# A change to a kernel

A Trainium2 kernel in Tile for eight cores. Each change is traced through the code before it is run; then its result is given, and at the end why.

## The inputs

From the reference program:

~~~python
D_MODEL = 2048
BATCH = 1
SEQ = 256
DEPTH = 1
N_META = 16
EPS = 1e-6
HEAD_DIM = 64
N_Q_HEADS = 16
N_KV_HEADS = 2
GROUP = N_Q_HEADS // N_KV_HEADS
WINDOW = 128
BLOCK = 128
Q_DIM = N_Q_HEADS * HEAD_DIM
KV_DIM = N_KV_HEADS * HEAD_DIM
LRU_WIDTH = 1024
LRU_BLOCKS = 16
LRU_BW = LRU_WIDTH // LRU_BLOCKS
CONV_W = 4
LRU_C = 8.0
IN_DIM = Q_DIM + 2 * KV_DIM + 2 * LRU_WIDTH
MIX_DIM = Q_DIM + LRU_WIDTH
PEER_HEADS = 8
N_KEYS = 128
N_EXPERTS = N_KEYS * N_KEYS
PEER_TOPK = 16
PEER_DK = 256
PEER_DK_HALF = PEER_DK // 2
PEER_CHUNK = 128
kernel_name = "hymba_swa_rglru_peer_block"
_drawn_inputs = setup_float32
def setup_float32(seed: int = 0) -> dict:
    key = jax.random.key(0)
    ks = jax.random.split(key, 24)
    f32 = jnp.float32
    def nrm(k, shape, scale):
        return jax.random.normal(k, shape, f32) * scale
    def gain(k, shape):
        return 1.0 + 0.02 * jax.random.normal(k, shape, f32)
    u_a = jax.random.uniform(ks[10], (DEPTH, LRU_WIDTH), f32, 0.9, 0.999)
    sig_l = u_a ** (1.0 / LRU_C)
    lru_lambda = jnp.log(sig_l) - jnp.log1p(-sig_l)
    return {
        "x": jax.random.normal(ks[0], (BATCH, SEQ, D_MODEL), f32),
        "meta_tokens": nrm(ks[1], (N_META, D_MODEL), 1.0),
        "norm_mix_g": gain(ks[2], (DEPTH, D_MODEL)),
        "w_in": nrm(ks[3], (DEPTH, D_MODEL, IN_DIM), D_MODEL ** -0.5),
        "b_in": nrm(ks[4], (DEPTH, IN_DIM), 0.02),
        "sinks": nrm(ks[5], (DEPTH, N_Q_HEADS), 0.5),
        "conv_w": nrm(ks[6], (DEPTH, CONV_W, LRU_WIDTH), CONV_W ** -0.5),
        "conv_b": nrm(ks[7], (DEPTH, LRU_WIDTH), 0.02),
        "w_r": nrm(ks[8], (DEPTH, LRU_BLOCKS, LRU_BW, LRU_BW), LRU_BW ** -0.5),
        "b_r": nrm(ks[9], (DEPTH, LRU_BLOCKS, LRU_BW), 0.02),
        "w_i": nrm(ks[11], (DEPTH, LRU_BLOCKS, LRU_BW, LRU_BW), LRU_BW ** -0.5),
        "b_i": nrm(ks[12], (DEPTH, LRU_BLOCKS, LRU_BW), 0.02),
        "lru_lambda": lru_lambda,
        "gn_attn_g": gain(ks[13], (DEPTH, Q_DIM)),
        "gn_lru_g": gain(ks[14], (DEPTH, LRU_WIDTH)),
        "w_out": nrm(ks[15], (DEPTH, MIX_DIM, D_MODEL), MIX_DIM ** -0.5),
        "norm_ffn_g": gain(ks[16], (DEPTH, D_MODEL)),
        "peer_wq": nrm(ks[17], (DEPTH, D_MODEL, PEER_HEADS * PEER_DK), D_MODEL ** -0.5),
        "peer_sub_keys": nrm(ks[18], (DEPTH, PEER_HEADS, 2, N_KEYS, PEER_DK_HALF), PEER_DK_HALF ** -0.5),
        "peer_u": nrm(ks[19], (DEPTH, N_EXPERTS, D_MODEL), D_MODEL ** -0.5),
        "peer_v": nrm(ks[20], (DEPTH, N_EXPERTS, D_MODEL), 0.5),
        "final_norm_g": gain(ks[21], (D_MODEL,)),
    }
def setup_float32(seed=0):
    import zlib
    import numpy as np
    out = dict(_drawn_inputs(seed))
    spreads = {}
    factors = {'sinks': 7.096, 'b_r': 5.897, 'b_i': 4.55, 'final_norm_g': 2.764}
    for name, (base, spread) in spreads.items():
        noise = np.random.default_rng([zlib.crc32(name.encode()), seed]).standard_normal(out[name].shape)
        drawn = base * np.exp(spread * noise) if base else spread * noise
        out[name] = __import__('jax').numpy.asarray(drawn.astype(out[name].dtype))
    for name, factor in factors.items():
        out[name] = (out[name] * factor).astype(out[name].dtype)
    return out
def setup_inputs():
    return {k: jnp.asarray(v).astype(jnp.bfloat16) for k, v in setup_float32(0).items()}
~~~

## The kernel

This version passes the check below.

~~~python
import concourse.bass as bass
import concourse.tile as tile
from concourse import mybir
from concourse.masks import make_identity
AL = ("core_a", "core_b", "hbm")
BF = mybir.dt.bfloat16
F32 = mybir.dt.float32
U32 = mybir.dt.uint32
ALU = mybir.AluOpType
ACT = mybir.ActivationFunctionType
AX = mybir.AxisListType
ET = mybir.EngineType
GROUPS = [list(range(8))]
EPS = 1e-6
NEG = -1e30
LNEXP = "natural_log_exp_and_others"
def input_shard_spec():
    return {
        "conv_w": (None, None, AL),
        "conv_b": (None, AL),
        "w_r": (None, AL, None, None),
        "w_i": (None, AL, None, None),
        "b_r": (None, AL, None),
        "b_i": (None, AL, None),
        "lru_lambda": (None, AL),
        "gn_attn_g": (None, AL),
        "gn_lru_g": (None, AL),
        "sinks": (None, AL),
        "norm_ffn_g": (None, AL),
        "w_out": (None, None, AL),
        "peer_wq": (None, None, AL),
        "peer_sub_keys": (None, AL, None, None, None),
        "peer_u": (None, AL, None),
        "peer_v": (None, AL, None),
    }
def kernel(tc, ins, outs):
    with tc.manual_schedule(engines={ET.PE, ET.Activation, ET.DVE, ET.SP, ET.Pool}):
        body(tc, ins, outs)
def body(tc, ins, outs):
    nc = tc.nc
    V, S, G, PE, SY = nc.vector, nc.scalar, nc.gpsimd, nc.tensor, nc.sync
    out = outs[0]
    def exch(dst, src, **pat):
        with tc.collective(replica_groups=GROUPS, shared_outs=[dst], sems=1) as cc:
            (recv,) = cc.sems
            cc.remote_dma_broadcast_einops(dst, src, remote_sem=recv, **pat)
            cc.wait_inc(recv, 16, acquire=[dst])
    const = tc.alloc_tile_pool(name="const", bufs=1)
    ut = tc.alloc_tile_pool(name="ut", bufs=1)
    ov = tc.alloc_tile_pool(name="ov", bufs=1)
    urp = tc.alloc_tile_pool(name="urp", bufs=1)
    mid = tc.alloc_tile_pool(name="mid", bufs=1)
    dram = tc.alloc_tile_pool(name="dram", bufs=1, space=bass.MemoryType.DRAM)
    psum = tc.alloc_tile_pool(name="psum", bufs=1, space=bass.MemoryType.PSUM)
    def mm():
        return psum.tile([128, 512], F32, name="mm", tag="mm", bufs=5)
    def tp():
        return psum.tile([128, 1024], BF, name="tp", tag="tp", bufs=3)
    xa = tc.alloc_tile_pool(name="xa", bufs=1)
    x, meta = ins["x"], ins["meta_tokens"]
    w_in, b_in = ins["w_in"], ins["b_in"]
    xt = [xa.tile([128, 2048], BF, name="xt%d" % i, tag="xs", bufs=3) for i in range(2)]
    mt = xa.tile([16, 2048], BF, name="mt")
    mt8 = xa.tile([128, 256], BF, name="mt8")
    vrA = xa.tile([16, 128], BF, name="vrA")
    vrB = xa.tile([11, 128], BF, name="vrB")
    V.memset(vrB[:], 0.0)
    vrC = xa.tile([4, 128], BF, name="vrC")
    wtmp = xa.tile([128, 2, 64], BF, name="wtmp")
    sinkb = const.tile([128, 2], BF, name="sinkb")
    S.dma_start(out=vrA[:], in_=ins["norm_mix_g"][0, :].rearrange("(k p) -> k p", p=128))
    SY.dma_start(out=mt[:], in_=meta[:, :])
    for i in range(2):
        SY.dma_start(out=xt[i][:], in_=x[0, i * 128:(i + 1) * 128, :])
    pidS = SY.partition_id()
    pidG = G.partition_id()
    p64 = (pidS // 4) * 64
    g64 = (pidG // 4) * 64
    idb = const.tile([128, 128], BF, name="idb")
    make_identity(nc, idb[:])
    S.dma_start(out=vrB[3:7, :], in_=ins["conv_w"][0, :, :])
    S.dma_start(out=vrB[7:8, :], in_=ins["conv_b"][0:1, :])
    S.dma_start(out=mt8[:], in_=meta.rearrange("r (c f) -> (r c) f", c=8))
    G.dma_start(out=vrB[8:9, :], in_=ins["b_r"].rearrange("a b c -> a (b c)"))
    G.dma_start(out=vrB[9:10, :], in_=ins["b_i"].rearrange("a b c -> a (b c)"))
    G.dma_start(out=vrB[10:11, :], in_=ins["lru_lambda"][0:1, :])
    G.dma_start(out=vrB[0:1, :], in_=b_in[0:1, bass.ds(pidG * 128 + 1280, 128)])
    for hh in range(2):
        G.dma_start(out=vrB[1 + hh:2 + hh, 0:64], in_=b_in[0:1, bass.ds(pidG * 128 + hh * 64, 64)])
    for j, nm in enumerate(("w_r", "w_i")):
        G.dma_start(out=wtmp[:, j, :], in_=ins[nm][0, :, :, :].rearrange("b c d -> (b c) d"))
    wi = [xa.tile([128, 16, n], BF, name="wi%d" % c) for c, n in enumerate((128, 128, 128, 0, 128)) if n]
    wv = w_in[0, :, :].rearrange("(k p) c -> p k c", p=128)
    SY.dma_start(out=wi[0][:], in_=wv[:, :, bass.ds(pidS * 128 + 1280, 128)])
    SY.dma_start(out=wi[1][:], in_=wv[:, :, bass.ds(pidS * 128, 128)])
    vrD = xa.tile([2, 128], BF, name="vrD")
    for hh in range(2):
        SY.dma_start(out=vrD[0:1, hh * 64:hh * 64 + 64], in_=b_in[0:1, bass.ds(p64 + 1024 + 128 * hh, 64)])
    SY.dma_start(out=vrD[1:2, :], in_=b_in[0:1, bass.ds(pidS * 128 + 2304, 128)])
    SY.dma_start(out=wi[2][:, :, 0:64], in_=wv[:, :, bass.ds(p64 + 1024, 64)])
    SY.dma_start(out=wi[2][:, :, 64:128], in_=wv[:, :, bass.ds(p64 + 1152, 64)])
    SY.dma_start(out=wi[3][:], in_=wv[:, :, bass.ds(pidS * 128 + 2304, 128)])
    idf = const.tile([128, 128], F32, name="idf")
    V.tensor_copy(idf[:], idb[:])
    ones = const.tile([128, 128], F32, name="ones")
    V.memset(ones[:], 1.0)
    onesb = const.tile([128, 1], BF, name="onesb")
    V.memset(onesb[:], 1.0)
    epsc = const.tile([128, 1], F32, name="epsc")
    V.memset(epsc[:], EPS)
    nc.scalar.preload_act_table_set(LNEXP)
    wbd = const.tile([128, 2, 128], BF, name="wbd")
    V.memset(wbd[:], 0.0)
    m8 = const.tile([128, 16], F32, name="m8")
    G.memset(m8[:], 1.0)
    G.affine_select(out=m8[:], in_=m8[:], compare_op=ALU.is_ge, fill=0.0, base=0, pattern=[[-8, 16]],
                    channel_multiplier=1)
    G.affine_select(out=m8[:], in_=m8[:], compare_op=ALU.is_ge, fill=0.0, base=7, pattern=[[8, 16]],
                    channel_multiplier=-1)
    vn = xa.tile([128, 3, 64], BF, name="vn")
    G.memset(vn[:, 0, :], 0.0)
    maskS = const.tile([128, 2, 418], BF, name="maskS")
    G.memset(maskS[:], 0.0)
    for h in range(2):
        G.affine_select(out=maskS[:, h, 17:145], in_=maskS[:, h, 17:145], compare_op=ALU.is_ge, fill=NEG,
                        base=0, pattern=[[-1, 128]], channel_multiplier=1)
        G.affine_select(out=maskS[:, h, 162:290], in_=maskS[:, h, 162:290], compare_op=ALU.is_gt, fill=NEG,
                        base=0, pattern=[[1, 128]], channel_multiplier=-1)
        G.affine_select(out=maskS[:, h, 290:418], in_=maskS[:, h, 290:418], compare_op=ALU.is_ge, fill=NEG,
                        base=0, pattern=[[-1, 128]], channel_multiplier=1)
    iota = const.tile([128, 128], BF, name="iota")
    G.iota(iota[:], pattern=[[1, 128]], base=0, channel_multiplier=0, allow_small_or_imprecise_dtypes=True)
    emi = xa.tile([128, 128], mybir.dt.int32, name="emi")
    G.iota(emi[:], pattern=[[1, 128]], base=128, channel_multiplier=-1)
    sel = const.tile([128, 8, 128], BF, name="sel")
    G.memset(sel[:], 0.0)
    G.dma_start(out=sinkb[:], in_=ins["sinks"][0, :].partition_broadcast(128))
    G.dma_start(out=vrC[0:1, :], in_=ins["gn_attn_g"][0:1, :])
    G.dma_start(out=vrC[1:2, :], in_=ins["gn_lru_g"][0:1, :])
    G.dma_start(out=vrC[2:4, :], in_=ins["norm_ffn_g"][0, :].rearrange("(k p) -> k p", p=128))
    wps = mm()
    for _ in range(26):
        PE.matmul(wps[:, 0:128], lhsT=idb[:], rhs=idb[:], start=True, stop=True)
    def transposed(rows, n, nm):
        t = tp()
        PE.transpose(t[:, 0:n], rows[:], idb[0:n, 0:n])
        v = const.tile([128, n], F32, name=nm)
        V.tensor_copy(v[:], t[:, 0:n])
        return v
    gA = transposed(vrA, 16, "gA")
    hT = xa.tile([128, 16, 272], BF, name="hT")
    t = tp()
    for k in range(16):
        PE.transpose(t[:, 16 * k:16 * k + 16], mt[:, k * 128:k * 128 + 128], idb[0:16, 0:16])
    V.tensor_tensor(out=hT[:, :, 0:16], in0=t[:, 0:256].rearrange("p (k r) -> p k r", k=16),
                    in1=gA[:].unsqueeze(2).to_broadcast([128, 16, 16]), op=ALU.mult)
    sq = xa.tile([128, 2048], BF, name="sq", tag="xs", bufs=3)
    ss = xa.tile([128, 3], F32, name="ss")
    S.activation(sq[:], xt[0][:], ACT.Square, accum_out=ss[:, 0:1])
    S.activation(sq[:], xt[1][:], ACT.Square, accum_out=ss[:, 1:2])
    S.activation(sq[:, 0:256], mt8[:], ACT.Square, accum_out=ss[:, 2:3])
    m8s = xa.tile([128, 16], F32, name="m8s")
    dgx = xa.tile([128, 2, 128], F32, name="dgx")
    for gk in range(4):
        if gk == 2:
            V.tensor_scalar(out=dgx[:, 0, :], in0=idf[:], scalar1=ss[:, 0:1], scalar2=None, op0=ALU.mult)
        if gk == 3:
            V.tensor_scalar(out=dgx[:, 1, :], in0=idf[:], scalar1=ss[:, 1:2], scalar2=None, op0=ALU.mult)
            V.tensor_scalar(out=m8s[:], in0=m8[:], scalar1=ss[:, 2:3], scalar2=None, op0=ALU.mult)
        t = tp()
        for i in range(2):
            for kk in range(4):
                k = gk * 4 + kk
                PE.transpose(t[:, kk * 256 + i * 128:kk * 256 + i * 128 + 128], xt[i][:, k * 128:k * 128 + 128], idb[:])
        for kk in range(4):
            k = gk * 4 + kk
            src = t[:, kk * 256:kk * 256 + 256]
            V.tensor_scalar(out=hT[:, k, 16:272], in0=src, scalar1=gA[:, k:k + 1], scalar2=None, op0=ALU.mult)
    def proj(w, m, ks=range(16), p=None):
        p = p or mm()
        for k in ks:
            PE.matmul(p[:m, 0:272], lhsT=w[:, k, 0:m], rhs=hT[:, k, :], start=(k == 0), stop=(k == 15))
        return p
    pxb = proj(wi[0], 128, range(10))
    psb = mm()
    PE.matmul(psb[:, 0:16], lhsT=ones[:], rhs=m8s[:], start=True, stop=True)
    for i in range(2):
        PE.matmul(psb[:, 16 + i * 128:144 + i * 128], lhsT=ones[:], rhs=dgx[:, i, :], start=True, stop=True)
    proj(wi[0], 128, range(10, 16), pxb)
    rsd = xa.tile([128, 272], F32, name="rsd")
    S.activation(rsd[:], psb[:, 0:272], ACT.Ln, bias=epsc[:], scale=1.0 / 2048)
    S.activation(rsd[:], rsd[:], ACT.Exp, scale=-0.5)
    vB = transposed(vrB, 11, "vB")
    for b in range(2):
        V.tensor_copy(wbd[b * 64:b * 64 + 64, :, b * 64:b * 64 + 64], wtmp[b * 64:b * 64 + 64, :, :])
    uT = [ut.tile([128, 16, 128], BF, name="uT%d" % e, offset=4096 * e) for e in range(16)]
    uraw = {}
    def gate_on(ld, pe):
        tc.add_manual_dep(ld.ins, pe.ins.name, mybir.DependencyInfo(
            mybir.DependencyClass.Sync, mybir.DependencyReason.DATA), reason="paced load")
    def uload(*es, on=None):
        for e in es:
            if 4 <= e < 7:
                uraw[e] = xa.tile([128, 2048], BF, name="urx%d" % e, tag="xs", bufs=3)
            else:
                uraw[e] = urp.tile([128, 2048], BF, name="ur", tag="ur", bufs=4)
            ld = SY.dma_start(out=uraw[e][:], in_=ins["peer_u"][0, e * 128:(e + 1) * 128, :])
            if on is not None:
                gate_on(ld, on)
    nfill = [0]
    after = {0: 7, 1: 8, 2: 9, 3: 10, 7: 11, 8: 12, 9: 13, 10: 14, 11: 15}
    def fill(engs):
        for c_ in engs:
            e, half = divmod(nfill[0], 2)
            if e >= 16:
                return
            nfill[0] += 1
            t = tp()
            for c in range(8):
                k = half * 8 + c
                PE.transpose(t[:, c * 128:c * 128 + 128], uraw[e][:, k * 128:k * 128 + 128], idb[:])
            dst = uT[e][:, half * 8:half * 8 + 8, :]
            src = t[:].rearrange("p (c x) -> p c x", c=8)
            if c_ == "S":
                S.copy(dst, src)
            elif c_ == "G":
                G.tensor_copy(dst, src)
            else:
                V.tensor_copy(dst, src)
            if half and e in after:
                uload(after[e])
    uload(0, 1)
    wo = ov.tile([128, 16, 256], BF, name="wo", offset=8320)
    SY.dma_start(out=wo[:], in_=ins["w_out"][0, :, :].rearrange("(k p) c -> p k c", p=128))
    uload(2)
    xsl = mid.tile([128, 2, 256], BF, name="xsl")
    SY.dma_start(out=xsl[:], in_=x[0, :, bass.ds(pidS * 256, 256)].rearrange("(i p) c -> p i c", p=128))
    uload(3)
    wq = mid.tile([128, 16, 256], BF, name="wq")
    SY.dma_start(out=wq[:], in_=ins["peer_wq"][0, :, :].rearrange("(k p) c -> p k c", p=128))
    sk = mid.tile([128, 2, 128], BF, name="sk")
    SY.dma_start(out=sk[:], in_=ins["peer_sub_keys"][0, 0, :, :, :].rearrange("a k d -> k a d"))
    lw = lambda nm, w=272, dt=F32: xa.tile([128, w], dt, name=nm)
    lam = vB[:, 10:11]
    la = const.tile([128, 4], F32, name="la")
    S.activation(la[:, 0:1], lam, ACT.Abs)
    S.activation(la[:, 0:1], la[:, 0:1], ACT.Exp, scale=-1.0)
    S.activation(la[:, 0:1], la[:, 0:1], ACT.Ln, bias=1.0)
    G.tensor_scalar(out=la[:, 1:2], in0=lam, scalar1=0.0, scalar2=None, op0=ALU.min)
    G.tensor_sub(la[:, 1:2], la[:, 1:2], la[:, 0:1])
    G.tensor_scalar(out=la[:, 2:3], in0=la[:, 1:2], scalar1=4.0, scalar2=None, op0=ALU.mult)
    G.tensor_scalar(out=la[:, 3:4], in0=la[:, 1:2], scalar1=-4.0, scalar2=None, op0=ALU.mult)
    hb = const.tile([128, 2], F32, name="hb")
    G.tensor_scalar(out=hb[:], in0=vB[:, 8:10], scalar1=0.5, scalar2=None, op0=ALU.mult)
    qb = const.tile([128, 2], F32, name="qb")
    G.tensor_scalar(out=qb[:], in0=vB[:, 1:3], scalar1=0.125, scalar2=None, op0=ALU.mult)
    nc.scalar.preload_act_table_set("exp_and_others")
    xb = lw("xb", 275)
    V.memset(xb[:, 0:3], 0.0)
    V.tensor_tensor(out=xb[:, 3:275], in0=pxb[:, 0:272], in1=rsd[:], op=ALU.mult)
    V.tensor_scalar(out=xb[:, 3:275], in0=xb[:, 3:275], scalar1=vB[:, 0:1], scalar2=None, op0=ALU.add)
    xc = lw("xc")
    V.tensor_scalar(out=xc[:], in0=xb[:, 0:272], scalar1=vB[:, 3:4], scalar2=vB[:, 7:8], op0=ALU.mult, op1=ALU.add)
    xcb = lw("xcb", 272, BF)
    for tap, dst in ((1, xc), (2, xc), (3, xcb), (3, xc)):
        V.scalar_tensor_tensor(out=dst[:], in0=xb[:, tap:tap + 272], scalar=vB[:, 3 + tap:4 + tap], in1=xc[:],
                               op0=ALU.mult, op1=ALU.add)
    pq = mm()
    for h in range(2):
        for k in range(16):
            PE.matmul(pq[0:64, h * 256:h * 256 + 256], lhsT=wi[1][:, k, h * 64:h * 64 + 64], rhs=hT[:, k, 16:272],
                      start=(k == 0), stop=(k == 15))
    pkv = proj(wi[2], 128)
    qf = xa.tile([64, 2, 256], F32, name="qf")
    V.tensor_tensor(out=qf[:], in0=pq[0:64, :].rearrange("p (h t) -> p h t", h=2),
                    in1=rsd[0:64, 16:272].unsqueeze(1).to_broadcast([64, 2, 256]), op=ALU.mult)
    V.tensor_scalar(out=emi[:], in0=emi[:], scalar1=15, scalar2=None, op0=ALU.bitwise_and)
    emf = const.tile([128, 128], F32, name="emf")
    V.tensor_scalar(out=emf[:], in0=emi[:], scalar1=0.0, scalar2=None, op0=ALU.is_equal)
    for g in range(8):
        G.tensor_copy(sel[:, g, :].rearrange("p (j d) -> p j d", d=8)[:, :, g:g + 1], emf[:, 0:16].unsqueeze(2))
    same = const.tile([128, 128], F32, name="same")
    G.tensor_copy(same[:].rearrange("p (j d) -> p j d", d=8), m8[:].unsqueeze(2).to_broadcast([128, 16, 8]))
    qT = xa.tile([64, 2, 256], BF, name="qT")
    for h in range(2):
        S.activation(qT[:, h, :], qf[:, h, :], ACT.Identity, bias=qb[0:64, h:h + 1], scale=0.125)
    vD = transposed(vrD, 2, "vD")
    th = []
    for j in range(2):
        p = mm()
        PE.matmul(p[:, 0:272], lhsT=wbd[:, j, :], rhs=xcb[:], start=True, stop=True)
        t = lw("th%d" % j)
        S.activation(t[:], p[:, 0:272], ACT.Tanh, bias=hb[:, j:j + 1], scale=0.5)
        th.append(t)
    av, tz = lw("av"), lw("tz")
    S.activation(av[:], th[0][:], ACT.Exp, bias=la[:, 2:3], scale=la[:, 2:3])
    S.activation(tz[:], th[0][:], ACT.Tanh, bias=la[:, 3:4], scale=la[:, 3:4])
    m2, bx = lw("m2"), lw("bx")
    S.activation(m2[:], av[:], ACT.Square)
    nc.scalar.preload_act_table_set(LNEXP)
    kf = lw("kf")
    kvT = xa.tile([128, 272], BF, name="kvT")
    V.tensor_tensor(out=kf[:], in0=pkv[:, 0:272], in1=rsd[:], op=ALU.mult)
    V.tensor_scalar(out=kvT[:], in0=kf[:], scalar1=vD[:, 0:1], scalar2=None, op0=ALU.add)
    pg = proj(wi[3], 128)
    vC = transposed(vrC, 4, "vC")
    V.scalar_tensor_tensor(out=m2[:], in0=m2[:], scalar=1.0, in1=tz[:], op0=ALU.add, op1=ALU.mult)
    V.tensor_scalar(out=m2[:], in0=m2[:], scalar1=1e-18, scalar2=None, op0=ALU.max)
    ga, gi = lw("ga", 256), lw("gi", 256)
    V.tensor_tensor(out=ga[:], in0=pg[:, 16:272], in1=rsd[:, 16:272], op=ALU.mult)
    V.tensor_scalar(out=ga[:], in0=ga[:], scalar1=vD[:, 1:2], scalar2=None, op0=ALU.add)
    S.activation(m2[:], m2[:], ACT.Ln)
    S.activation(m2[:], m2[:], ACT.Exp, scale=0.5)
    S.activation(gi[:], ga[:], ACT.Square)
    for h in range(2):
        for c in (16, 161):
            G.tensor_copy(maskS[:, h, c:c + 1], sinkb[:, h:h + 1])
    t = tp()
    for c, (a, n) in enumerate(((0, 16), (16, 128), (144, 128))):
        PE.transpose(t[0:n, c * 64:c * 64 + 64], kvT[64:128, a:a + n], idb[64:128, 64:128])
    nh = [(0, 0), (0, 1), (1, 0), (1, 1)]
    ps, st, pr, pT = [], [], [], []
    for n, h in nh:
        p = mm()
        w = 145 + 128 * n
        PE.matmul(p[:, 0:w], lhsT=idb[:], rhs=maskS[:, h, 145 * n:145 * n + w], start=True, stop=False)
        q_ = qT[:, h, n * 128:n * 128 + 128]
        PE.matmul(p[:, 0:16], lhsT=q_, rhs=kvT[0:64, 0:16], start=False, stop=False)
        PE.matmul(p[:, 17:w], lhsT=q_, rhs=kvT[0:64, 16:w - 1], start=False, stop=True)
        ps.append(p)
    V.tensor_copy(vn[0:16, 0, :], t[0:16, 0:64])
    V.tensor_copy(vn[:, 1:3, :], t[:, 64:192].rearrange("p (c d) -> p c d", c=2))
    V.scalar_tensor_tensor(out=bx[:], in0=th[1][:], scalar=1.0, in1=xc[:], op0=ALU.add, op1=ALU.mult)
    for a, (n, h) in enumerate(nh):
        w = 145 + 128 * n
        st.append(xa.tile([128, 3], F32, name="st%d" % a))
        pr.append(xa.tile([128, 273], BF, name="pr%d" % a))
        V.reduce_max(out=st[a][:, 0:1], in_=ps[a][:, 0:w], axis=AX.X, negate=True)
        S.activation(pr[a][:, 0:w], ps[a][:, 0:w], ACT.Exp, bias=st[a][:, 0:1], accum_out=st[a][:, 1:2])
    hs = lw("hs")
    def soft(a):
        n, h = nh[a]
        w = 145 + 128 * n
        V.reciprocal(st[a][:, 2:3], st[a][:, 1:2])
        V.tensor_scalar(out=pr[a][:, 0:w], in0=pr[a][:, 0:w], scalar1=st[a][:, 2:3], scalar2=None, op0=ALU.mult)
        t = tp()
        chunks = ((0, 17), (17, 128), (145, 128))[:2 + n]
        for c, (o, w) in enumerate(chunks):
            PE.transpose(t[0:w, c * 128:c * 128 + 128], pr[a][:, o:o + w], idb[:])
        pt = xa.tile([128, 3, 128], BF, name="pT%d" % a)
        pT.append((pt, t))
    def pcopy(a):
        n, h = nh[a]
        pt, t = pT[a]
        S.copy(pt[0:17, 0, :], t[0:17, 0:128])
        V.tensor_copy(pt[:, 1:2 + n, :], t[:, 128:256 + 128 * n].rearrange("p (c q) -> p c q", q=128))
    soft(0)
    soft(1)
    V.tensor_scalar(out=gi[:], in0=gi[:], scalar1=-2.0 * 0.7978845608028654 * 0.044715,
                    scalar2=-2.0 * 0.7978845608028654, op0=ALU.mult, op1=ALU.add)
    V.scalar_tensor_tensor(out=bx[:], in0=bx[:], scalar=0.5, in1=m2[:], op0=ALU.mult, op1=ALU.mult)
    soft(2)
    pcopy(0)
    pcopy(1)
    soft(3)
    V.tensor_tensor_scan(out=hs[:], data0=av[:], data1=bx[:], initial=0.0, op0=ALU.mult, op1=ALU.add)
    pcopy(2)
    V.tensor_mul(gi[:], gi[:], ga[:])
    pcopy(3)
    V.tensor_scalar(out=gi[:], in0=gi[:], scalar1=80.0, scalar2=None, op0=ALU.min)
    S.activation(gi[:], gi[:], ACT.Exp)
    S.activation(gi[:], gi[:], ACT.Ln, bias=1.0)
    po = [mm(), mm()]
    for a, (n, h) in enumerate(nh):
        chunks = (17, 128, 128)[:2 + n]
        for c, w in enumerate(chunks):
            PE.matmul(po[n][64 * h:64 * h + 64, 0:128], lhsT=vn[0:w, c, :], rhs=pT[a][0][0:w, c, :],
                      start=(c == 0), stop=(c == len(chunks) - 1))
    msgA = mid.tile([128, 130], F32, name="msgA")
    msgL = mid.tile([128, 130], F32, name="msgL")
    oA = ov.tile([128, 8, 130], F32, name="oA", offset=0)
    oL = ov.tile([128, 8, 130], F32, name="oL", offset=4160)
    osq = xa.tile([128, 2, 256], BF, name="osq")
    pss = mm()
    def ssq(j, msg):
        for i in range(2):
            c = j * 2 + i
            pe = PE.matmul(pss[:, c:c + 1], lhsT=osq[:, j, i * 128:i * 128 + 128], rhs=onesb[:], start=True,
                           stop=True)
        V.tensor_copy(msg[:, 128:130], pss[:, 2 * j:2 * j + 2])
        return pe
    mA = msgA[:].bitcast(BF)
    V.tensor_scalar(out=mA[:, 0:128], in0=po[0][:, 0:128], scalar1=vC[:, 0:1], scalar2=None, op0=ALU.mult)
    S.activation(osq[:, 0, 128:256], po[1][:, 0:128], ACT.Square)
    S.activation(osq[:, 0, 0:128], po[0][:, 0:128], ACT.Square)
    S.activation(gi[:], gi[:], ACT.Exp, scale=-1.0)
    V.tensor_scalar(out=mA[:, 128:256], in0=po[1][:, 0:128], scalar1=vC[:, 0:1], scalar2=None, op0=ALU.mult)
    gh = lw("gh", 256)
    V.tensor_mul(gh[:], ga[:], hs[:, 16:272])
    ssq(0, msgA)
    ol = lw("ol", 256)
    V.tensor_mul(ol[:], gi[:], gh[:])
    S.activation(osq[:, 1, :], ol[:], ACT.Square)
    V.tensor_scalar(out=msgL[:].bitcast(BF)[:, 0:256], in0=ol[:], scalar1=vC[:, 1:2], scalar2=None, op0=ALU.mult)
    uload(4, 5, 6, on=ssq(1, msgL))
    with tc.collective(replica_groups=GROUPS, shared_outs=[oA[:], oL[:]], sems=2) as cc:
        for sem, o, m in zip(cc.sems, (oA, oL), (msgA, msgL)):
            cc.remote_dma_broadcast_einops(o[:], m[:], remote_sem=sem, repeat="R p f -> S p R f")
        for sem, o in zip(cc.sems, (oA, oL)):
            cc.wait_inc(sem, 16, acquire=[o[:]])
    fill("VSVS")
    rs = mid.tile([128, 4], F32, name="rs")
    h1 = mid.tile([128, 2, 256], F32, name="h1")
    msg2 = mid.tile([128, 258], F32, name="msg2")
    hgF = mid.tile([128, 8, 258], F32, name="hgA")
    hgA = hgF[:].bitcast(BF)
    hsq = mid.tile([128, 256], F32, name="hsq")
    def rsqrt(dst, src, n):
        S.activation(dst, src, ACT.Ln, bias=epsc[0:dst.shape[0], :], scale=1.0 / n)
        S.activation(dst, dst, ACT.Exp, scale=-0.5)
    def half(j, o):
        V.reduce_sum(out=rs[:, 2 * j:2 * j + 2], in_=o[:, :, 128:130].rearrange("p r c -> p c r"), axis=AX.X)
        rsqrt(rs[:, 2 * j:2 * j + 2], rs[:, 2 * j:2 * j + 2], 1024)
        ob = o[:].bitcast(BF)
        for i in range(2):
            p = mm()
            for r in range(8):
                PE.matmul(p[:, 0:256], lhsT=ob[:, r, i * 128:i * 128 + 128], rhs=wo[:, j * 8 + r, :],
                          start=(r == 0), stop=(r == 7))
            V.scalar_tensor_tensor(out=h1[:, i, :], in0=p[:, 0:256], scalar=rs[:, 2 * j + i:2 * j + i + 1],
                                   in1=(xsl if j == 0 else h1)[:, i, :], op0=ALU.mult, op1=ALU.add)
    half(0, oA)
    half(1, oL)
    pt2 = [mm(), mm()]
    for i in range(2):
        S.activation(hsq[:], h1[:, i, :], ACT.Square, accum_out=msg2[:, 256 + i:257 + i])
        for b in range(2):
            PE.transpose(pt2[b][:, i * 128:i * 128 + 128], h1[:, i, b * 128:b * 128 + 128], idf[:])
    m2b = msg2[:].bitcast(BF)
    V.tensor_scalar(out=m2b[:, 0:256], in0=pt2[0][:, 0:256], scalar1=vC[:, 2:3], scalar2=None, op0=ALU.mult)
    S.mul(m2b[:, 256:512], pt2[1][:, 0:256], vC[:, 3:4])
    exch(hgF[:], msg2[:], repeat="R p f -> S p R f")
    fill("VSVSVSVSVS")
    xa.release()
    late = tc.alloc_tile_pool(name="late", bufs=1, reuse_waits="tile")
    t = tp()
    for a in range(2):
        PE.transpose(t[:, a * 128:a * 128 + 128], sk[:, a, :], idb[:])
    kTs = late.tile([128, 2, 128], BF, name="kTs")
    V.tensor_copy(kTs[:], t[:, 0:256].rearrange("p (a k) -> p a k", a=2))
    rs2 = late.tile([128, 2], F32, name="rs2")
    V.reduce_sum(out=rs2[:], in_=hgF[:, :, 256:258].rearrange("p r c -> p c r"), axis=AX.X)
    rsqrt(rs2[:], rs2[:], 2048)
    dg = late.tile([128, 2, 128], F32, name="dg")
    for i in range(2):
        V.tensor_scalar(out=dg[:, i, :], in0=idf[:], scalar1=rs2[:, i:i + 1], scalar2=None, op0=ALU.mult)
    qp = late.tile([128, 2, 2, 256], BF, name="qp")
    for a in range(2):
        p = mm()
        for k in range(16):
            PE.matmul(p[:, 0:256], lhsT=wq[:, k, a * 128:a * 128 + 128],
                      rhs=hgA[:, k // 2, (k % 2) * 256:(k % 2) * 256 + 256], start=(k == 0), stop=(k == 15))
        S.copy(qp[:, 0, a, :], p[:, 0:256])
        V.tensor_tensor(out=qp[:, 1, a, :], in0=p[:, 0:256], in1=qp[:, 0, a, :], op=ALU.subtract)
    prb = mm()
    for i in range(2):
        PE.matmul(prb[:, i * 128:i * 128 + 128], lhsT=ones[:], rhs=dg[:, i, :], start=True, stop=True)
    rsb = late.tile([128, 256], F32, name="rsb")
    S.copy(rsb[:], prb[:, 0:256])
    sc = []
    for i in range(2):
        p = mm()
        for a in range(2):
            for l in range(2):
                PE.matmul(p[:, a * 128:a * 128 + 128], lhsT=qp[:, l, a, i * 128:i * 128 + 128], rhs=kTs[:, a, :],
                          start=(l == 0), stop=(l == 1))
        s_ = late.tile([128, 2, 128], F32, name="sc%d" % i)
        S.copy(s_[:], p[:, 0:256].rearrange("p (a k) -> p a k", a=2))
        sc.append(s_)
    W = [None] * 16
    acs = [None] * 16
    pu = [None] * 16
    last = [None]
    def umm(e):
        pu[e] = mm()
        for k in range(16):
            last[0] = PE.matmul(pu[e][:, 0:256], lhsT=uT[e][:, k, :],
                      rhs=hgA[:, k // 2, (k % 2) * 256:(k % 2) * 256 + 256], start=(k == 0), stop=(k == 15))
    def uac(*es):
        for e in es:
            acs[e] = late.tile([128, 256], F32, name="ac", tag="ac", bufs=8)
            V.tensor_mul(acs[e][:], pu[e][:, 0:256], rsb[:])
            W[e] = ut.tile([128, 256], BF, name="W%d" % e, offset=4096 * e)
    def gelu(*es):
        for e in es:
            S.activation(W[e][:], acs[e][:], ACT.Gelu_apprx_tanh)
    def top16(val, idx, src, scr):
        V.max(out=val[:, 0:8], in_=src)
        V.max_index(idx[:, 0:8], val[:, 0:8], src)
        V.match_replace(out=scr, in_to_replace=val[:, 0:8], in_values=src, imm_value=-3.0e38)
        V.max(out=val[:, 8:16], in_=scr)
        V.max_index(idx[:, 8:16], val[:, 8:16], scr)
    tk = [{} for _ in range(2)]
    def topk(i):
        d = tk[i]
        lt = lambda nm, shp, dt: late.tile(shp, dt, name="%s%d" % (nm, i))
        s2 = lt("s2", [128, 256], F32)
        tv, ti = lt("tv", [128, 2, 16], F32), lt("ti", [128, 2, 16], U32)
        for a in range(2):
            top16(tv[:, a, :], ti[:, a, :], sc[i][:, a, :], s2[:, a * 128:a * 128 + 128])
        d["tif"] = lt("tif", [128, 2, 16], BF)
        V.tensor_copy(d["tif"][:], ti[:])
        yield
        cand = lt("cand", [128, 16, 16], F32)
        V.tensor_tensor(out=cand[:], in0=tv[:, 0, :].unsqueeze(2).to_broadcast([128, 16, 16]),
                        in1=tv[:, 1, :].unsqueeze(1).to_broadcast([128, 16, 16]), op=ALU.add)
        bv, bi = lt("bv", [128, 16], F32), lt("bi", [128, 16], U32)
        top16(bv[:], bi[:], cand[:].rearrange("p a b -> p (a b)"), s2[:])
        d["sm"] = sm = lt("sm", [128, 4], F32)
        V.tensor_scalar(out=sm[:, 0:1], in0=bv[:, 0:1], scalar1=rs2[:, i:i + 1], scalar2=-1.0,
                        op0=ALU.mult, op1=ALU.mult)
        d["we"] = we = lt("we", [128, 16], F32)
        S.activation(we[:], bv[:], ACT.Exp, bias=sm[:, 0:1], scale=rs2[:, i:i + 1], accum_out=sm[:, 1:2])
        yield
        ab = lt("ab", [128, 2, 16], U32)
        V.tensor_scalar(out=ab[:, 0, :], in0=bi[:], scalar1=4, scalar2=None, op0=ALU.logical_shift_right)
        V.tensor_scalar(out=ab[:, 1, :], in0=bi[:], scalar1=15, scalar2=None, op0=ALU.bitwise_and)
        abf = lt("abf", [128, 2, 16], BF)
        V.tensor_copy(abf[:], ab[:])
        d["pkv"] = pkv = lt("pkv", [128, 3, 16], BF)
        for a in range(2):
            eq = late.tile([128, 16, 16], BF, name="eq", tag="eq", bufs=2)
            V.tensor_tensor(out=eq[:], in0=abf[:, a, :].unsqueeze(2).to_broadcast([128, 16, 16]),
                            in1=iota[:, 0:16].unsqueeze(1).to_broadcast([128, 16, 16]), op=ALU.is_equal)
            V.tensor_tensor(out=eq[:], in0=eq[:], in1=d["tif"][:, a, :].unsqueeze(1).to_broadcast([128, 16, 16]),
                            op=ALU.mult)
            with nc.allow_low_precision("small exact integers"):
                V.reduce_sum(out=pkv[:, a, :], in_=eq[:], axis=AX.X)
        V.reciprocal(sm[:, 1:2], sm[:, 1:2])
        V.tensor_scalar(out=pkv[:, 2, :], in0=we[:], scalar1=sm[:, 1:2], scalar2=None, op0=ALU.mult)
        yield
    exf = [None, None]
    nxf = [None, None]
    def topk_b(i):
        t = tp()
        for v in range(3):
            PE.transpose(t[0:16, v * 128:v * 128 + 128], tk[i]["pkv"][:, v, :], idb[:])
        pack = late.tile([16, 8, 3, 16], BF, name="pack%d" % i)
        V.tensor_copy(pack[:], t[0:16, 0:384].rearrange("k (v s j) -> k s v j", v=3, s=8))
        exr = late.tile([128, 48], BF, name="exr%d" % i)
        exch(exr[:], pack[:].rearrange("k s v t -> k s (v t)"), rearrange="R k S f -> S (R k) f")
        exf[i] = late.tile([128, 48], F32, name="exf%d" % i)
        nxf[i] = late.tile([128, 16], F32, name="nxf%d" % i)
        G.tensor_copy(exf[i][:], exr[:])
        G.tensor_scalar(out=nxf[i][:], in0=exr[:, 0:16], scalar1=-1.0, scalar2=None, op0=ALU.mult)
    gs = [ov.tile([128, 8, 16, 16], BF, name="gs%d" % i, offset=4096 * i) for i in range(2)]
    gr = [ov.tile([128, 8, 16, 16], BF, name="gr%d" % i, offset=8320 + 4096 * i) for i in range(2)]
    oab = {}
    def onehots(i, q):
        for tt in range(4):
            k = q * 4 + tt
            oa = late.tile([128, 128], BF, name="oa", tag="oa", bufs=8)
            ob = late.tile([128, 128], BF, name="ob", tag="ob", bufs=8)
            if tt == 3:
                S.activation(oa[:], iota[:], ACT.Abs, bias=nxf[i][:, k:k + 1])
                S.activation(oa[:], oa[:], ACT.Relu, bias=1.0, scale=-1.0)
            else:
                eng = G if tt == 2 else V
                eng.tensor_scalar(out=oa[:], in0=iota[:], scalar1=exf[i][:, k:k + 1], scalar2=None, op0=ALU.is_equal)
            V.tensor_scalar(out=ob[:], in0=iota[:], scalar1=exf[i][:, 16 + k:17 + k],
                                                scalar2=exf[i][:, 32 + k:33 + k], op0=ALU.is_equal, op1=ALU.mult)
            oab[i, k] = (oa, ob)
    def gmat(i, q):
        p = mm()
        for tt in range(4):
            oa, ob = oab[i, q * 4 + tt]
            PE.matmul(p[:, tt * 128:tt * 128 + 128], lhsT=ob[:], rhs=oa[:], start=True, stop=True)
        S.copy(gs[i][:, :, :, q * 4:q * 4 + 4], p[:].rearrange("p (t s i) -> p s i t", t=4, s=8))
    def gsend(i):
        exch(gr[i][:].rearrange("p r i t -> p r (i t)"), gs[i][:].rearrange("p s i t -> p s (i t)"),
             rearrange="R p S f -> S p R f")
    res = late.tile([128, 2, 256], F32, name="res")
    v2 = [late.tile([128, 2048], BF, name="v%d" % e) for e in range(12)]
    vb = [a[:] for a in v2]
    def vload(*es):
        for e in es:
            if e >= 12:
                vb.append(urp.tile([128, 2048], BF, name="vr%d" % e, tag="ur", bufs=4)[:])
            ld = SY.dma_start(out=vb[e], in_=ins["peer_v"][0, e * 128:(e + 1) * 128, :])
            if last[0] is not None:
                gate_on(ld, last[0])
    exch(res[:], h1[:], rearrange="R (S j) i f -> S (j R) i f")
    t0, t1 = topk(0), topk(1)
    next(t0)
    vload(0)
    umm(0)
    fill("S")
    vload(1)
    umm(1)
    uac(0)
    next(t0)
    fill("SS")
    vload(2)
    umm(2)
    uac(1)
    next(t0)
    fill("SS")
    vload(3)
    umm(3)
    uac(2)
    next(t1)
    fill("SS")
    vload(4)
    umm(4)
    uac(3)
    topk_b(0)
    next(t1)
    fill("SS")
    vload(5)
    umm(5)
    uac(4)
    next(t1)
    nc.scalar.preload_act_table_set("gelu_apprx_tanh_and_others")
    fill("SS")
    vload(6)
    umm(6)
    uac(5)
    gelu(0, 1, 2, 3)
    onehots(0, 0)
    fill("SS")
    vload(7)
    umm(7)
    uac(6)
    gelu(4, 5, 6)
    topk_b(1)
    onehots(0, 1)
    fill("SS")
    gmat(0, 0)
    vload(8)
    umm(8)
    uac(7)
    gelu(7)
    onehots(0, 2)
    fill("SS")
    gmat(0, 1)
    vload(9)
    umm(9)
    uac(8)
    gelu(8)
    onehots(0, 3)
    fill("SS")
    gmat(0, 2)
    vload(10)
    umm(10)
    uac(9)
    gelu(9)
    gmat(0, 3)
    gsend(0)
    onehots(1, 0)
    onehots(1, 1)
    fill("SS")
    vload(11)
    umm(11)
    uac(10)
    gelu(10)
    gmat(1, 0)
    onehots(1, 2)
    fill("SS")
    vload(12)
    umm(12)
    uac(11)
    gelu(11)
    gmat(1, 1)
    onehots(1, 3)
    fill("SS")
    vload(13)
    umm(13)
    uac(12)
    gelu(12)
    gmat(1, 2)
    fill("SS")
    vload(14)
    umm(14)
    uac(13)
    gelu(13)
    gmat(1, 3)
    gsend(1)
    vload(15)
    umm(15)
    uac(14)
    gelu(14)
    uac(15)
    gelu(15)
    nc.scalar.preload_act_table_set(LNEXP)
    gF = late.tile([128, 256], BF, name="gF")
    fg = ins["final_norm_g"]
    G.dma_start(out=gF[:], in_=fg.rearrange("(d f) -> d f", d=8).unsqueeze(0).to_broadcast([16, 8, 256]))
    fs = late.tile([128, 4], F32, name="fs")
    pf = [None, None]
    recv = {}
    def wmul(i):
        for e in range(16):
            w3 = W[e][:, i * 128:i * 128 + 128].rearrange("p (r j) -> p r j", r=8)
            V.tensor_mul(w3, w3, gr[i][:, :, e, :])
    def vchunk(i, d, parts=1):
        n = i * 4 + d
        st_ = ut.tile([128, 512], BF, name="ost%d" % n, offset=4096 * n + 1024)
        rb = ut.tile([128, 512], BF, name="rb%d" % n, offset=4096 * n + 2048)
        recv[i, d] = rb
        w = 512 // parts
        for c in range(0, 512, w):
            p = mm()
            for e in range(16):
                PE.matmul(p[:, 0:w], lhsT=W[e][:, i * 128:i * 128 + 128], rhs=vb[e][:, d * 512 + c:d * 512 + c + w],
                          start=(e == 0), stop=(e == 15))
            if i or d % 2:
                S.copy(st_[:, c:c + w], p[:, 0:w])
            else:
                V.tensor_copy(st_[:, c:c + w], p[:, 0:w])
            exch(rb[:, c:c + w], st_[:, c:c + w], rearrange="R (S j) f -> S (R j) f")
    def fold(i, d):
        if d == 0:
            pf[i] = psum.tile([128, 512], F32, name="pf%d" % i, tag="tp", bufs=3)
        for b in range(2):
            PE.matmul(pf[i][:, 0:256], lhsT=sel[:, 2 * d + b, :], rhs=recv[i, d][:, b * 256:b * 256 + 256],
                      start=(d == 0 and b == 0), stop=(d == 3 and b == 1))
    yt = [None, None]
    def final_a(i):
        yt[i] = y = ut.tile([128, 256], F32, name="y%d" % i, offset=(8 + i) * 4096 + 1024)
        V.tensor_add(y[:], pf[i][:, 0:256], res[:, i, :])
        ysq = ut.tile([128, 256], F32, name="ysq%d" % i, offset=(10 + i) * 4096 + 1024)
        S.activation(ysq[:], y[:], ACT.Square, accum_out=fs[:, 2 * i:2 * i + 1])
    def final_b(i):
        y = yt[i]
        pz = psum.tile([128, 512], F32, name="pz%d" % i, tag="tp", bufs=3)
        PE.matmul(pz[:, 0:1], lhsT=same[:], rhs=fs[:, 2 * i:2 * i + 1], start=True, stop=True)
        rsqrt(fs[:, 2 * i + 1:2 * i + 2], pz[:, 0:1], 2048)
        yb = ut.tile([128, 256], BF, name="yb%d" % i, offset=(12 + i) * 4096 + 1024)
        V.scalar_tensor_tensor(out=yb[:], in0=y[:], scalar=fs[:, 2 * i + 1:2 * i + 2], in1=gF[:],
                               op0=ALU.mult, op1=ALU.mult)
        yA = ov.tile([128, 8, 256], BF, name="yA%d" % i, offset=4096 * i)
        exch(yA[:], yb[:], repeat="R p f -> S p R f")
        ov_ = out[0, i * 128:(i + 1) * 128, :].rearrange("(r j) (d f) -> (j d) r f", r=8, d=8)
        SY.dma_start(out=ov_, in_=yA[:])
    wmul(0)
    vchunk(0, 0)
    wmul(1)
    vchunk(0, 1)
    vchunk(0, 2)
    fold(0, 0)
    vchunk(0, 3)
    fold(0, 1)
    fold(0, 2)
    vchunk(1, 0)
    fold(0, 3)
    final_a(0)
    vchunk(1, 1)
    final_b(0)
    vchunk(1, 2)
    fold(1, 0)
    vchunk(1, 3, 2)
    fold(1, 1)
    fold(1, 2)
    fold(1, 3)
    final_a(1)
    final_b(1)
    late.release()
    psum.release()
    dram.release()
    mid.release()
    urp.release()
    ov.release()
    ut.release()
    const.release()
~~~

## The check

Each version is built for the chip and then run in the instruction-level simulator with its race detector on. The run must end, and the outputs must be finite and agree with the reference within bounds. A version can fail by a data race, a semaphore race, a deadlock, NaN or inf, wrong values, a read of memory that it has not written, or a refusal by the build. The simulator fills memory that was never written with NaN and refuses most reads of bytes that still belong to an earlier tile. Tile gives a tile its slot at its first write; tiles of one tag take their slots in the order in which the code first writes them, while other ready work may be reordered; a deadlock over slots is found when the kernel is built.

## Change 1, to the kernel above

~~~diff
--- before.py
+++ after.py
@@ -209,26 +209,34 @@
                 gate_on(ld, on)
     nfill = [0]
     after = {0: 7, 1: 8, 2: 9, 3: 10, 7: 11, 8: 12, 9: 13, 10: 14, 11: 15}
-    def fill(engs):
+    held = []
+    def flip(bank=tp):
+        e, half = divmod(nfill[0], 2)
+        nfill[0] += 1
+        t = bank()[:]
+        if bank is mm:
+            t = t.bitcast(BF)
+        for c in range(8):
+            k = half * 8 + c
+            PE.transpose(t[:, c * 128:c * 128 + 128], uraw[e][:, k * 128:k * 128 + 128], idb[:])
+        return e, half, t
+    def evac(eng, f, hold=False):
+        e, half, t = f
+        dst = uT[e][:, half * 8:half * 8 + 8, :]
+        src = t.rearrange("p (c x) -> p c x", c=8)
+        if eng == "S":
+            S.copy(dst, src)
+        else:
+            V.tensor_copy(dst, src)
+        if half and e in after:
+            if hold:
+                held.append(after[e])
+            else:
+                uload(after[e])
+    def fill(engs, hold=False):
         for c_ in engs:
-            e, half = divmod(nfill[0], 2)
-            if e >= 16:
-                return
-            nfill[0] += 1
-            t = tp()
-            for c in range(8):
-                k = half * 8 + c
-                PE.transpose(t[:, c * 128:c * 128 + 128], uraw[e][:, k * 128:k * 128 + 128], idb[:])
-            dst = uT[e][:, half * 8:half * 8 + 8, :]
-            src = t[:].rearrange("p (c x) -> p c x", c=8)
-            if c_ == "S":
-                S.copy(dst, src)
-            elif c_ == "G":
-                G.tensor_copy(dst, src)
-            else:
-                V.tensor_copy(dst, src)
-            if half and e in after:
-                uload(after[e])
+            if nfill[0] < 32:
+                evac(c_, flip(), hold)
     uload(0, 1)
     wo = ov.tile([128, 16, 256], BF, name="wo", offset=8320)
     SY.dma_start(out=wo[:], in_=ins["w_out"][0, :, :].rearrange("(k p) c -> p k c", p=128))
@@ -354,6 +362,7 @@
         pt, t = pT[a]
         S.copy(pt[0:17, 0, :], t[0:17, 0:128])
         V.tensor_copy(pt[:, 1:2 + n, :], t[:, 128:256 + 128 * n].rearrange("p (c q) -> p c q", q=128))
+    f0, f1 = flip(mm), flip(mm)
     soft(0)
     soft(1)
     V.tensor_scalar(out=gi[:], in0=gi[:], scalar1=-2.0 * 0.7978845608028654 * 0.044715,
@@ -362,14 +371,14 @@
     soft(2)
     pcopy(0)
     pcopy(1)
+    evac("S", f0, True)
     soft(3)
     V.tensor_tensor_scan(out=hs[:], data0=av[:], data1=bx[:], initial=0.0, op0=ALU.mult, op1=ALU.add)
     pcopy(2)
     V.tensor_mul(gi[:], gi[:], ga[:])
     pcopy(3)
     V.tensor_scalar(out=gi[:], in0=gi[:], scalar1=80.0, scalar2=None, op0=ALU.min)
-    S.activation(gi[:], gi[:], ACT.Exp)
-    S.activation(gi[:], gi[:], ACT.Ln, bias=1.0)
+    evac("S", f1, True)
     po = [mm(), mm()]
     for a, (n, h) in enumerate(nh):
         chunks = (17, 128, 128)[:2 + n]
@@ -393,22 +402,29 @@
     V.tensor_scalar(out=mA[:, 0:128], in0=po[0][:, 0:128], scalar1=vC[:, 0:1], scalar2=None, op0=ALU.mult)
     S.activation(osq[:, 0, 128:256], po[1][:, 0:128], ACT.Square)
     S.activation(osq[:, 0, 0:128], po[0][:, 0:128], ACT.Square)
+    S.activation(gi[:], gi[:], ACT.Exp)
+    S.activation(gi[:], gi[:], ACT.Ln, bias=1.0)
     S.activation(gi[:], gi[:], ACT.Exp, scale=-1.0)
+    f2 = flip()
     V.tensor_scalar(out=mA[:, 128:256], in0=po[1][:, 0:128], scalar1=vC[:, 0:1], scalar2=None, op0=ALU.mult)
     gh = lw("gh", 256)
     V.tensor_mul(gh[:], ga[:], hs[:, 16:272])
     ssq(0, msgA)
+    f3 = flip()
+    evac("S", f2, True)
     ol = lw("ol", 256)
     V.tensor_mul(ol[:], gi[:], gh[:])
     S.activation(osq[:, 1, :], ol[:], ACT.Square)
     V.tensor_scalar(out=msgL[:].bitcast(BF)[:, 0:256], in0=ol[:], scalar1=vC[:, 1:2], scalar2=None, op0=ALU.mult)
     uload(4, 5, 6, on=ssq(1, msgL))
+    evac("V", f3, True)
+    uload(held.pop(0))
     with tc.collective(replica_groups=GROUPS, shared_outs=[oA[:], oL[:]], sems=2) as cc:
         for sem, o, m in zip(cc.sems, (oA, oL), (msgA, msgL)):
             cc.remote_dma_broadcast_einops(o[:], m[:], remote_sem=sem, repeat="R p f -> S p R f")
         for sem, o in zip(cc.sems, (oA, oL)):
             cc.wait_inc(sem, 16, acquire=[o[:]])
-    fill("VSVS")
+    fill("VSVS", True)
     rs = mid.tile([128, 4], F32, name="rs")
     h1 = mid.tile([128, 2, 256], F32, name="h1")
     msg2 = mid.tile([128, 258], F32, name="msg2")
@@ -435,12 +451,13 @@
     for i in range(2):
         S.activation(hsq[:], h1[:, i, :], ACT.Square, accum_out=msg2[:, 256 + i:257 + i])
         for b in range(2):
-            PE.transpose(pt2[b][:, i * 128:i * 128 + 128], h1[:, i, b * 128:b * 128 + 128], idf[:])
+            last = PE.transpose(pt2[b][:, i * 128:i * 128 + 128], h1[:, i, b * 128:b * 128 + 128], idf[:])
     m2b = msg2[:].bitcast(BF)
     V.tensor_scalar(out=m2b[:, 0:256], in0=pt2[0][:, 0:256], scalar1=vC[:, 2:3], scalar2=None, op0=ALU.mult)
     S.mul(m2b[:, 256:512], pt2[1][:, 0:256], vC[:, 3:4])
+    uload(*held, on=last)
     exch(hgF[:], msg2[:], repeat="R p f -> S p R f")
-    fill("VSVSVSVSVS")
+    fill("VSVSVSVS")
     xa.release()
     late = tc.alloc_tile_pool(name="late", bufs=1, reuse_waits="tile")
     t = tp()
@@ -593,62 +610,63 @@
     t0, t1 = topk(0), topk(1)
     next(t0)
     vload(0)
+    fill("S")
     umm(0)
     fill("S")
     vload(1)
     umm(1)
     uac(0)
     next(t0)
-    fill("SS")
+    fill("S")
     vload(2)
     umm(2)
     uac(1)
     next(t0)
-    fill("SS")
+    fill("S")
     vload(3)
     umm(3)
     uac(2)
     next(t1)
-    fill("SS")
+    fill("S")
     vload(4)
     umm(4)
     uac(3)
     topk_b(0)
     next(t1)
-    fill("SS")
+    fill("S")
     vload(5)
     umm(5)
     uac(4)
     next(t1)
     nc.scalar.preload_act_table_set("gelu_apprx_tanh_and_others")
-    fill("SS")
+    fill("S")
     vload(6)
     umm(6)
     uac(5)
     gelu(0, 1, 2, 3)
     onehots(0, 0)
-    fill("SS")
+    fill("S")
     vload(7)
     umm(7)
     uac(6)
     gelu(4, 5, 6)
     topk_b(1)
     onehots(0, 1)
-    fill("SS")
+    fill("S")
     gmat(0, 0)
     vload(8)
     umm(8)
     uac(7)
     gelu(7)
     onehots(0, 2)
-    fill("SS")
+    fill("S")
     gmat(0, 1)
     vload(9)
     umm(9)
     uac(8)
     gelu(8)
     onehots(0, 3)
-    fill("SS")
+    fill("S")
     gmat(0, 2)
     vload(10)
     umm(10)
@@ -658,27 +676,27 @@
     gsend(0)
     onehots(1, 0)
     onehots(1, 1)
-    fill("SS")
+    fill("S")
     vload(11)
     umm(11)
     uac(10)
     gelu(10)
     gmat(1, 0)
     onehots(1, 2)
-    fill("SS")
+    fill("S")
     vload(12)
     umm(12)
     uac(11)
     gelu(11)
     gmat(1, 1)
     onehots(1, 3)
-    fill("SS")
+    fill("S")
     vload(13)
     umm(13)
     uac(12)
     gelu(12)
     gmat(1, 2)
-    fill("SS")
+    fill("S")
     vload(14)
     umm(14)
     uac(13)
~~~

### Trace

1. Hunks in order.
- H1: `fill` is split into `flip` (8 PE transposes of `uraw[e]` into a `tp` or bitcast `mm` bank) and `evac` (copy to `uT[e]`). A `held` list defers `uload`.
- H2: `f0, f1 = flip(mm), flip(mm)` before `soft(0)`; tag `mm`, bufs=5.
- H3: `evac("S", f0)` after `pcopy(1)`, `evac("S", f1)` before `po`; the `gi` Exp and Ln leave.
- H4: `gi` Exp and Ln reinserted; `f2`, `f3` on `tp`; `uload(held.pop(0))`; `fill("VSVS", True)`.
- H5: `last = PE.transpose(...)`; `uload(*held, on=last)`; `fill` cut from 10 to 8 halves.
- H6: `fill("S")` before `umm(0)`; every later `fill("SS")` becomes `fill("S")`.

2. Operand legality in `flip(mm)`. `[128,512]` F32 bitcast to BF is `[128,1024]`, 2 KiB, one bank. Each transpose writes 128 bf16 columns at byte 256·c, an aligned even run. The Trainium skill, "PSUM — Partial Sum Buffer", says transposes write the input dtype uncast, and that aligned even runs land at their own addresses. ScalarE reads bf16 from PSUM, which is allowed. Whether the builder accepts `bitcast` on a PSUM view is not shown by the printed lines; nothing printed rules it out.

3. `mm` slots around H2. The last allocations are `pg`, `ps0`..`ps3`, then `f0`, `f1`, `po0`, `po1`, `pss`.
- `f0` needs a free slot. `pg` is released after `V.tensor_tensor(out=ga..., in0=pg...)`, issued well before.
- `f1` needs one more. `ps[0]` is last read by `S.activation(pr[a], ps[a], Exp...)`, issued before the flips and independent of them.
- PE order is `ps` matmuls, `f0`, `f1`, then the `soft` transposes. The Exp on `ps0` waits only for DVE `reduce_max`, which precedes `soft(0)`.
- `po0` and `po1` take slots freed by `ps1`..`ps3`. With `f0`, `f1`, `po0`, `po1` and `pss` live, the count is at most 5, and both evacs are issued before `po`.

No cycle forms here. `uraw[0]` was loaded by `uload(0, 1)`.

4. `tp` slots. `soft(0)`, `soft(1)` and `soft(2)` hold three slots. `soft(3)` needs `pcopy(0)`, which is issued before it. The inserted `evac("S", f0)` depends only on the earlier PE flips. `f2` and `f3` come after `pcopy(3)`, and each is evacuated in the same stretch. At most two are live, against three slots.

5. The `gi` chain. The order is now min 80, Exp, Ln(+1), Exp(−1) on ACT, then `V.tensor_mul(ol, gi, gh)`. The arithmetic is unchanged, so `ol` is the same.

6. The name `last`. H5 binds it to an instruction, used at once in `uload(*held, on=last)`. `last = [None]` rebinds it before `umm` and `vload` run. Both uses see the intended object.

7. The `held` list and `ur` slots (bufs=4: `uraw` 0–3).
- `f1` (e0, half 1) holds 7; `f3` (e1, half 1) holds 8.
- `pop(0)` loads 7 into the slot of `uraw[0]`, already transposed.
- `fill("VSVS", True)` covers e2 and e3 and holds 9 and 10.
- `uload(8, 9, 10)` takes the slots of `uraw` 1–3, all transposed before `last` on PE.
- `fill("VSVSVSVS")` covers e4..e7. Blocks 4–6 come from `uload(4, 5, 6)`, still before `xa.release()`. The second half of e7 triggers `uload(11)`.

Every block is loaded before its flip.

8. The count of `nfill` against `umm`. It stands at 4 after `f3`, 8 after `VSVS`, 16 after the eight halves: `uT[0..7]` complete. In the passing code it was 14, then +1, then +2 per step, so `umm(e)` always found 2e+2 halves or more.

Each `fill("S")` now adds one:

| before | `nfill` | needed (2e+2) |
|---|---|---|
| `umm(0)` | 17 | 2 |
| `umm(1)` | 18 | 4 |
| `umm(7)` | 24 | 16 |
| `umm(10)` | 27 | 22 |
| `umm(13)` | 30 | 28 |
| `umm(14)` | 31 | 30 |

In general `nfill` = 17+e before `umm(e)`, which suffices for e ≤ 15 if a fill precedes each one.

9. Does a fill precede `umm(15)`? The tail is untouched by the diff: `umm(14)`, `uac(13)`, `gelu(13)`, `gmat(1, 3)`, `gsend(1)`, `vload(15)`, `umm(15)`. It has no `fill`.

Recount of the calls: one before `umm(0)`, then one before each of `umm(1)`..`umm(14)`, 15 in all, and 16 + 15 = 31. The last flip has index 30, which is e = 15, half 0. Index 31 is never issued, so `uT[15][:, 8:16, :]` has no writer. `umm(15)` reads `lhsT=uT[e][:, k, :]` for k = 8..15. Those are bytes 61440+2048 to 61440+4096 of pool `ut`. No tile writes them earlier: `W[e]` sits at 4096·e for 512 bytes, and `ost` and `rb` come later with n ≤ 7.

10. Do the loads stall before that point? Flip index j runs before `umm(j−16)`.
- e8 finishes at index 17 and loads 12; e9 at 19 loads 13; e10 at 21 loads 14; e11 at 23 (before `umm(7)`) loads 15.
- e12 flips at indices 24 and 25, after its load. e15 flips at index 30.

All loads precede their flips.

11. `vload` into tag `ur`. Allocation order is ..., 12, 13, 14, 15, `vr12`..`vr15`.
- `vr12` is issued after index 28; `uraw[12]` finished at 25.
- `vr13` follows index 29; `uraw[13]` finished at 27.
- `vr14` follows index 30; `uraw[14]` finished at 29.
- `vr15` needs `uraw[15]`, whose last reader is index 30, already issued.

The missing flip only releases that slot earlier. The SP queue never waits on a later PE instruction, so no deadlock arises.

12. Gating in H5. `uload(8, 9, 10, on=last)` sits on SP ahead of `exch(hgF...)` and waits on a PE transpose that `msg2` itself needs. That transpose depends on the first collective, already completed. The lowering of `exch` is not printed. By the printed lines no wait points forward.

13. `W[e]` overlays `uT[e]` at the same offset. It is written in `gelu(e)`, after `umm(e)` and `uac(e)`, and all flips of block e precede `umm(e)`. The overlay order holds.

14. Weighing. Steps 2–7 and 10–13 close; the bitcast PSUM view in step 2 remains a small build risk. The fault in step 9 is certain on every schedule. `umm(15)` reads half of `uT[15]` that nothing wrote. The read comes first; any NaN in `pu[15]`, `W[15]` and the output follows from it. If the simulator let the read through on its NaN fill, the failure would be reported as NaN instead. The forecast is failure by a read of unwritten memory.

Verdict before the run: it reads memory that it has not written, or goes out of bounds (chance of passing: 2 in 100).

### Result

The version read memory that it had not written, or went out of bounds.

~~~text
concourse.bass_interp.WorkerFailure: Worker process crashed during simulation: 1 (exit code 1), 2 (exit code 1), 3 (exit code 1), 4 (exit code 1), 5 (exit code 1), 6 (exit code 1), 7 (exit code 1), 8 (exit code 1)
Worker 1 raised RuntimeError: Attempt to read data for sbuf tensor uT15_370 (id: 55) accessed memory that's uninitialized
(The other workers' errors are in this exception's `raised`, and on stderr.)
~~~

## Trying a fix

Step 9 of the trace found it. The tensor `uT15_370` is `uT[15]`, whose second half, flip index 31, is never made, and `umm(15)` reads it. The repair is one more `fill("S")`, placed before `vload(15)`, because `vr15` takes the slot of `uraw[15]` that this flip reads.

~~~diff
--- before.py
+++ after.py
@@ -704,4 +704,5 @@
     gmat(1, 3)
     gsend(1)
+    fill("S")
     vload(15)
     umm(15)
~~~

With 16 single fills `nfill` reaches 32, so both halves of `uT[15]` are written before `umm(15)`. The load of `vr15` waits for a PE flip that precedes it in the code, so no cycle arises. The flip needs one of three `tp` banks, and the earlier ones are all evacuated. The remaining risk is a second fault hidden later in the kernel, or in the bitcast bank of `flip(mm)`; both look small. Chance of passing: 91 in 100.

The patched version passed the check.

The run confirms that the count was the fault and that the bitcast bank of `flip(mm)` works in the simulator; it was not run on a chip. The patch cures the fault and adds the order that the missing flip needs: `vr15` waits for the flip that reads `uraw[15]`, and the copy of the last half comes before the matmuls of `umm(15)` from k = 8, which read it. All single fills of the change stay. The code shows no other block short of a flip.

## Why change 1 failed

Each block needs two flips before its `umm`, so 16 blocks need 32. The rule comes from the code: `divmod(nfill[0], 2)` picks block and half, and only `evac` writes `uT[e]`.

Before the change the same `umm(15)` had no `fill` of its own either. It was protected by an ample budget: 4 + 10 + 1 + 13·2 = 41 requests, capped at 32. The change makes 4 single flips (`f0` to `f3`), 4 in `fill("VSVS", True)`, 8 in `fill("VSVSVSVS")` and 15 in the single fills, 31 in all.

A chip would be harmed too (not run): by the code, half the contraction for block 15 would use whatever those SBUF bytes held, giving wrong `pu[15]` and `W[15]`.

The trace in hindsight. Step 9 decided it, and the table in step 8 and the load indices in steps 10 and 11 hold on a recount. The first result settles step 2's doubt: the build accepted `bitcast` on the `mm` tile, since the run reached simulation. It also settles step 14's doubt: the read was refused before any NaN was reported. Step 12 rested on the unprinted lowering of `exch`. The patched version keeps those lines and passes, so the check finds no deadlock there. The trace named no second fault, and the patched version showed none.

To carry over. When a change redistributes calls to a counter-driven helper such as `fill`, add up the calls against the total it must reach (32 halves here). Also compare the running count in front of each consumer with what that consumer needs (2e + 2 before `umm(e)`), the last one included. A consumer needs no call directly in front of it if the count is already high enough.
